# A change to a kernel

A Trainium2 kernel in Tile for eight cores. Each change is traced through the code before it is run; then its result is given, and at the end why.

## The inputs

From the reference program:

~~~python
D_MODEL = 1024
BATCH = 1
SEQ = 512
DEPTH = 2
CONV_WIDTH = 512
CONV_KSIZE = 3
ATTN_HEADS = 8
HEAD_DIM = 64
ATTN_WIDTH = ATTN_HEADS * HEAD_DIM
IDX_HEADS = 8
IDX_DIM = 64
INDEX_TOPK = 256
Q_BLOCK = 128
ROPE_THETA = 10000.0
POOL_WINDOWS = (2, 4, 8, 16)
POOL_GROUPS = 4
POOL_WIDTH = 512
POOL_GROUP_DIM = POOL_WIDTH // POOL_GROUPS
N_BRANCHES = 3
RMS_EPS = 1e-6
IN_SPLITS = (CONV_WIDTH, CONV_WIDTH, CONV_WIDTH, CONV_WIDTH,
             ATTN_WIDTH, ATTN_WIDTH, ATTN_WIDTH, ATTN_WIDTH,
             IDX_HEADS * IDX_DIM, IDX_DIM, IDX_HEADS,
             POOL_WIDTH, POOL_WIDTH,
             N_BRANCHES * D_MODEL)
IN_WIDTH = 4 * CONV_WIDTH + 4 * ATTN_WIDTH + IDX_HEADS * IDX_DIM + IDX_DIM + IDX_HEADS + 2 * POOL_WIDTH + N_BRANCHES * D_MODEL
kernel_name = "hybrid_gated_conv_dsa_pool_trunk"
_drawn_inputs = setup_float32
def setup_float32(seed: int = 0) -> dict:
    key = jax.random.key(0)
    ks = jax.random.split(key, 13)
    f32 = jnp.float32
    L = DEPTH
    return {
        "x": jax.random.normal(ks[0], (BATCH, SEQ, D_MODEL), f32),
        "norm_g": 1.0 + 0.1 * jax.random.normal(ks[1], (L, D_MODEL), f32),
        "w_in": jax.random.normal(ks[2], (L, D_MODEL, IN_WIDTH), f32) * D_MODEL ** -0.5,
        "conv_w": jax.random.normal(ks[3], (L, CONV_KSIZE, CONV_WIDTH), f32) * CONV_KSIZE ** -0.5,
        "w_out_conv": jax.random.normal(ks[4], (L, CONV_WIDTH, D_MODEL), f32) * CONV_WIDTH ** -0.5,
        "q_norm_g": 1.0 + 0.1 * jax.random.normal(ks[5], (L, HEAD_DIM), f32),
        "k_norm_g": 1.0 + 0.1 * jax.random.normal(ks[6], (L, HEAD_DIM), f32),
        "w_out_attn": jax.random.normal(ks[7], (L, ATTN_WIDTH, D_MODEL), f32) * ATTN_WIDTH ** -0.5,
        "pool_w": jax.random.normal(ks[8], (L, POOL_GROUPS, POOL_GROUP_DIM, POOL_GROUP_DIM), f32) * POOL_GROUP_DIM ** -0.5,
        "pool_scale": 1.0 + 0.1 * jax.random.normal(ks[9], (L, POOL_WIDTH), f32),
        "w_out_pool": jax.random.normal(ks[10], (L, POOL_WIDTH, D_MODEL), f32) * POOL_WIDTH ** -0.5,
        "w_o": jax.random.normal(ks[11], (L, D_MODEL, D_MODEL), f32) * D_MODEL ** -0.5,
    }
def setup_float32(seed=0):
    import zlib
    import numpy as np
    out = dict(_drawn_inputs(seed))
    spreads = {}
    factors = {'q_norm_g': 6.33, 'k_norm_g': 7.092}
    for name, (base, spread) in spreads.items():
        noise = np.random.default_rng([zlib.crc32(name.encode()), seed]).standard_normal(out[name].shape)
        drawn = base * np.exp(spread * noise) if base else spread * noise
        out[name] = __import__('jax').numpy.asarray(drawn.astype(out[name].dtype))
    for name, factor in factors.items():
        out[name] = (out[name] * factor).astype(out[name].dtype)
    return out
def setup_inputs():
    return {k: jnp.asarray(v).astype(jnp.bfloat16) for k, v in setup_float32(0).items()}
~~~

## The kernel

This version passes the check below.

~~~python
from contextlib import nullcontext
import math
import numpy as np
import ml_dtypes
from concourse import mybir
import concourse.bass as bass
from concourse.libnrt import CoreAddress, logical_to_physical_core_id, get_dma_mask_from_physical as mask
A = mybir.AluOpType
F = mybir.ActivationFunctionType
X = mybir.AxisListType
bf = mybir.dt.bfloat16
f16 = mybir.dt.float16
f32 = mybir.dt.float32
f8 = mybir.dt.float16
G = [list(range(8))]
NEG = -1e30
def input_shard_spec():
    return {"x": (None, ("core_a", "core_b", "hbm"), None)}
def _tables():
    inv = 1.0 / (10000.0 ** (np.arange(0, 64, 2, dtype=np.float32) / np.float32(64)))
    ang = np.arange(512, dtype=np.float32)[:, None] * inv[None, :].astype(np.float32)
    c, s = np.cos(ang).T, np.sin(ang).T
    C = np.concatenate([c, c, c, c], 0).astype(np.float32)
    S = np.concatenate([-s, s, -s, s], 0).astype(np.float32)
    t = np.arange(512)
    mask = np.zeros((8, 128, 256), ml_dtypes.bfloat16)
    for r in range(8):
        q = r * 64 + np.arange(64)
        for a in range(2):
            mask[r, 64 * a:64 * a + 64] = np.where(t[None, 256 * a:256 * a + 256] <= q[:, None], 0.0, NEG)
    band = np.zeros((8, 128, 272), np.float16)
    tp = np.arange(128)
    for r in range(8):
        w = (2, 4, 8, 16)[r // 2]
        d = tp[None, :] - tp[:, None]
        inw = (d >= 0) & (d < w)
        cnt = np.minimum(tp + 1, w).astype(np.float64)
        band[r, :, 0:128] = inw / cnt[None, :] - (d == 0)
        band[r, :, 128:256] = inw / float(w) - (d == 0)
        d2 = np.arange(16)[None, :] + 128 - tp[:, None]
        band[r, :, 256:272] = (d2 < w) / float(w)
    tm = lambda z: np.ascontiguousarray(z[:64].T.reshape(4, 128, 64).transpose(1, 0, 2)).astype(np.float32)
    rope = np.ascontiguousarray(np.concatenate([tm(C)[:, :, 0:32], tm(S)], 2))
    core = np.concatenate([C.reshape(128, 8, 64).transpose(1, 0, 2), S.reshape(128, 8, 64).transpose(1, 0, 2)], 2)
    return np.ascontiguousarray(core).astype(np.float32), np.eye(128).astype(ml_dtypes.bfloat16), band, rope, mask
def kernel(tc, ins, outs):
    nc = tc.nc
    out = outs[0]
    core, ident, band, rope, causal = _tables()
    dident = nc.inline_tensor(ident, name="tabident")
    dcore = nc.inline_tensor(core, name="tabcore")
    dband = nc.inline_tensor(band, name="tabband")
    dmask = nc.inline_tensor(causal, name="tabmask")
    drope = nc.inline_tensor(rope, name="tabrope")
    pid = nc.sync.partition_id()
    w_in = [ins["w_in"][l].rearrange("(k p) n -> p k n", p=128) for l in range(2)]
    with tc.sbuf_pool(name="cst", bufs=1) as K, tc.sbuf_pool(name="wts", bufs=1) as W, \
            tc.sbuf_pool(name="act", bufs=1) as P, tc.sbuf_pool(name="tmp", bufs=1) as T, \
            tc.psum_pool(name="psc", bufs=4) as QS, tc.psum_pool(name="ppj", bufs=4) as QP:
        def ld(shape, src, dt, name, pool=K):
            t = pool.tile(shape, dt, name=name)
            nc.sync.dma_start(out=t[:], in_=src)
            return t
        def exchange(dst, src, stream, behind=None, **pat):
            slots = 20 if not opened else 1
            opened.append(stream)
            with (tc.issue_after(behind.ins) if behind is not None else nullcontext()), tc.collective(replica_groups=G, shared_outs=[dst], sems=slots, stream=f"{stream}{len(opened)}") as cc:
                r = cc.sems[-1]
                inc = cc.remote_dma_broadcast_einops(dst, src, remote_sem=r, **pat)
                trig.append(cc.triggers[-1])
                return cc.wait_inc(r, inc, acquire=[dst])
        mhalf = K.tile([128, 8], f32, name="mhalf")
        nc.vector.memset(mhalf[:], -0.5)
        warmed = T.tile([128, 1], f32, name="warmed")
        nc.scalar.activation(out=warmed[:], in_=mhalf[:, 0:1], func=F.Square)
        hh = P.tile([128, 8, 64], f16, name="hh")
        nc.vector.memset(hh[:], 0.0)
        ones = K.tile([128, 1], f32, name="ones")
        nc.vector.memset(ones[:], 1.0)
        idb = K.tile([128, 128], bf, name="idb")
        nc.scalar.dma_start(out=idb[:], in_=dident[:, :])
        x_own = K.tile([64, 1024], bf, name="x_own", tag="xown")
        nc.sync.dma_start(out=x_own[:], in_=ins["x"][0])
        stg0 = K.tile([16, 128], bf, name="stg0")
        nc.scalar.dma_start(out=stg0[:], in_=ins["norm_g"][:, :].rearrange("l (k p) -> (l k) p", p=128))
        pid_act = nc.scalar.partition_id()
        tb = K.tile([128, 128], f32, name="tb")
        nc.scalar.dma_start(out=tb[:], in_=dcore[bass.ds(pid_act, 1)].rearrange("a p f -> (a p) f"))
        gnr = K.tile([1, 2, 2, 64], bf, name="gnr")
        onesb = K.tile([1, 128], bf, name="onesb")
        nc.vector.memset(onesb[:], 1.0)
        Co, So = tb[:, 0:64], tb[:, 64:128]
        cmt = K.tile([128, 256], bf, name="cmt")
        cmask = cmt[:]
        idt = K.tile([128, 128], f32, name="idt")
        nc.gpsimd.tensor_copy(idt[:], idb[:])
        permt = K.tile([128, 128], f32, name="permt")
        hv2 = lambda z: z.rearrange("p (g h d) -> p g h d", g=2, h=2)
        nc.gpsimd.tensor_copy(hv2(permt[:]), hv2(idt[:])[:, :, ::-1, :])
        selt = K.tile([128, 2, 64], f16, name="selt")
        stg = K.tile([32, 128], bf, name="stg")
        nc.vector.memset(stg[:], 0.0)
        gnb = K.tile([128, 2, 2, 64], bf, name="gnb")
        chain = []
        opened = []
        trig = []
        gate = [None]
        deep = [3]
        def stream(dst, src):
            depth = deep[0]
            d = nc.sync.dma_start(out=dst, in_=src)
            if len(chain) >= depth:
                after(d, chain[-depth])
            if gate[0] is not None:
                after(d, gate[0])
                gate[0] = None
            chain.append(d)
        def after(d, e):
            tc.add_manual_dep(d.ins, e.ins.name, mybir.DependencyInfo(mybir.DependencyClass.Sync, mybir.DependencyReason.DATA), reason="pace")
        wl = [{}, {}]
        half = nc.sync.snap(pid % 2)
        grp = nc.sync.snap(pid // 2)
        def load(l, *names):
            w, wi = wl[l], w_in[l]
            def piece(t, lo, start, n, k0=0, k1=8):
                src = wi[:, k0:k1, start:start + n] if isinstance(start, int) else wi[:, k0:k1, bass.ds(start, n)]
                stream(t[:, k0:k1, lo:lo + n], src)
            for nm in names:
                if nm == "idx":
                    w["ikw"] = W.tile([128, 8, 72], bf, name=f"wikw{l}")
                    w["idx"] = W.tile([128, 8, 512], bf, name=f"widx{l}", tag="widxA" if l == 0 else "widxB")
                    w["ikr"] = W.tile([128, 8, 2, 64], bf, name=f"wikr{l}", tag="wikr")
                    piece(w["ikw"], 0, 4608, 72)
                    for k, k1 in ((0, 2), (2, 4), (4, 6), (6, 8)) if l == 0 else ((0, 2), (2, 4), (4, 8)):
                        piece(w["idx"], 0, 4096, 512, k, k1)
                elif nm in ("kq", "cA", "cB", "ag"):
                    w[nm] = W.tile([128, 8, 128], bf, name=f"w{nm}{l}")
                    for i, c in enumerate({"kq": (2560, 2048), "cA": (512, 0), "cB": (1024, 1536), "ag": (3584, 5192)}[nm]):
                        piece(w[nm], 64 * i, pid * 64 + c, 64)
                elif nm == "uv":
                    w["uv"] = W.tile([128, 8, 192], bf, name=f"wuv{l}")
                    piece(w["uv"], 0, grp * 128 + 4680, 128)
                elif nm == "v":
                    piece(w["uv"], 128, pid * 64 + 3072, 64)
                elif nm == "mg":
                    w["mg"] = W.tile([128, 8, 384], bf, name=f"wmg{l}")
                    piece(w["mg"], 0, pid * 384 + 5704, 384)
                elif nm == "pw":
                    w["pw"] = W.tile([128, 64], bf, name=f"wpw{l}")
                    stream(w["pw"][:], ins["pool_w"][l, bass.ds(grp, 1), :, bass.ds(half * 64, 64)].rearrange("g c d -> (g c) d"))
                else:
                    key = {"oc": "w_out_conv", "op": "w_out_pool", "oa": "w_out_attn", "oa2": "w_out_attn"}.get(nm, "w_o")
                    lo, hi = {"wo": (0, l), "wo2": (l, 7), "wo3": (7, 8), "oa": (0, 3 + l), "oa2": (3, 4)}.get(nm, (0, 4))
                    if key == "w_o":
                        src = ins[key][l].rearrange("(k p) n -> p k n", p=128)
                    else:
                        src = ins[key][l].rearrange("(p k) n -> p k n", k=4)
                    if nm == "wo2" and not l:
                        w["wo"] = W.tile([128, 8, 1024], bf, name="wwo")
                    elif lo == 0:
                        w[nm] = W.tile([128, 8 if nm == "wo" else 4, 1024], bf, name=f"w{nm}")
                    for k in range(lo, hi):
                        stream(w[nm[:2]][:, k], src[:, k])
        def rotate(l):
            eng = nc.gpsimd
            src, dst = wl[l]["ikw"][:, :, 0:64], wl[l]["ikr"]
            eng.tensor_copy(dst[:, :, 0, :], src)
            eng.tensor_copy(dst[:, :, 1, :].rearrange("p k (h d) -> p k h d", h=2), src.rearrange("p k (h d) -> p k h d", h=2)[:, :, ::-1, :])
        deep[0] = 11
        load(0, "idx")
        load(0, "kq")
        stream(cmt[:], dmask[bass.ds(pid, 1)].rearrange("a p f -> (a p) f"))
        ropet = K.tile([128, 4, 96], f32, name="ropet")
        stream(ropet[:], drope[:, :, :])
        for i, key in enumerate(("k_norm_g", "q_norm_g")):
            nc.sync.dma_start(out=gnr[:, :, i, :], in_=ins[key][:, :].unsqueeze(0))
        bandt = K.tile([128, 272], f16, name="bandt")
        def small_tables():
            nc.sync.dma_start(out=stg[18:24, 0:64], in_=ins["conv_w"][:, :, bass.ds(pid * 64, 64)].rearrange("l j c -> (l j) c"))
            nc.sync.dma_start(out=stg[24:26, 64:128], in_=ins["pool_scale"][:, bass.ds(pid * 64, 64)])
            nc.sync.dma_start(out=bandt[:], in_=dband[bass.ds(pid, 1)].rearrange("a p f -> (a p) f"))
        jt = QS.tile([128, 512], f32, name="sc")
        def keep(n, pt, src=hh):
            for _ in range(n):
                nc.tensor.matmul(pt[:], src[:, 0:2, :].rearrange("p a b -> p (a b)"), src[:].rearrange("p a b -> p (a b)"), start=True, stop=True)
        fl = lambda z: z.rearrange("p a b -> p (a b)")
        keep(6, jt)
        gt = K.tile([128, 32], f32, name="gt")
        xT = K.tile([128, 8, 64], f32, name="xT0")
        rotate(0)
        id16 = K.tile([128, 128], f16, name="id16")
        id2 = K.tile([128, 128], f16, name="id2")
        idh = K.tile([128, 128], f16, name="idh")
        def idents():
            nc.gpsimd.tensor_scalar(out=id16[:], in0=idt[:], scalar1=0.5, scalar2=None, op0=A.mult)
            nc.gpsimd.tensor_scalar(out=id2[:], in0=idt[:], scalar1=2.0, scalar2=None, op0=A.mult)
            for a in range(2):
                nc.gpsimd.tensor_scalar(out=selt[:, a, :], in0=idt[:, 64 * a:64 * a + 64], scalar1=1024.0, scalar2=None, op0=A.mult)
            nc.gpsimd.tensor_copy(idh[:], idt[:])
        def tables0():
            pg2 = QP.tile([128, 32], bf, name="pj")
            nc.tensor.transpose(pg2[:], stg[:], idb[0:32, 0:32])
            nc.scalar.activation(out=gt[:, 16:32], in_=pg2[:, 16:32], func=F.Copy, scale=0.5)
            for i in range(6):
                nc.scalar.activation(out=cdiag[:, i, :], in_=idt[0:64, 0:64], func=F.Copy, scale=gt[0:64, 18 + i:19 + i])
        def tables(l):
            nc.gpsimd.tensor_scalar(out=gnb[:, l, 1, :], in0=gnb[:, l, 1, :], scalar1=0.125, scalar2=None, op0=A.mult)
            for i in range(2):
                nc.gpsimd.tensor_tensor(out=rg[:, l, 0, :, i, :].rearrange("p b (h d) -> p b h d", h=2), in0=ropet[:, :, 0:32].unsqueeze(2).to_broadcast([128, 4, 2, 32]), in1=gnb[:, l, i, :].rearrange("p (h d) -> p h d", h=2).unsqueeze(1).to_broadcast([128, 4, 2, 32]), op=A.mult)
                gr = gnb[:, l, i, :].rearrange("p (h d) -> p h d", h=2)[:, ::-1, :]
                nc.gpsimd.tensor_tensor(out=rg[:, l, 1, :, i, :].rearrange("p b (h d) -> p b h d", h=2), in0=ropet[:, :, 32:96].rearrange("p b (h d) -> p b h d", h=2), in1=gr.unsqueeze(1).to_broadcast([128, 4, 2, 32]), op=A.mult)
        rg = K.tile([128, 2, 2, 4, 2, 64], f32, name="rg")
        cdiag = K.tile([64, 6, 64], f16, name="cdiag")
        def layer(l, xT):
            w = wl[l]
            last = l == 1
            xg = T.tile([128, 8, 64], f32, name="xg", tag="f", bufs=6)
            xh = P.tile([128, 8, 64], f16, name="xh")
            xl = P.tile([128, 8, 64], f16, name="xl")
            hs = [slice(0, 4), slice(4, 8)]
            gl = gt[:, l * 8:l * 8 + 8]
            jt2 = QS.tile([128, 512], f32, name="sc")
            if not last:
                px = QP.tile([128, 8, 64], bf, name="pj")
                for k in range(8):
                    nc.tensor.transpose(px[:, k, :], x_own[:, k * 128:(k + 1) * 128], idb[0:64, 0:64])
                pg = QP.tile([128, 16], bf, name="pj")
                nc.tensor.transpose(pg[:], stg0[:], idb[0:16, 0:16])
                nc.vector.tensor_copy(gt[:, 0:16], pg[:])
            ssum = T.tile([64, 1], f32, name="ssum")
            if last:
                sq = T.tile([128, 8, 64], f32, name="sq", tag="f", bufs=6)
                pst = QP.tile([64, 1], f32, name="pj")
                for h in hs:
                    nc.scalar.activation(out=sq[:, h], in_=xT[:, h], func=F.Square)
                keep(2, jt2)
                for k in range(8):
                    nc.tensor.matmul(pst[:], sq[:, k, :], ones[:], start=k == 0, stop=k == 7)
            else:
                pst = ssum
                sq = T.tile([64, 1024], bf, name="sq", tag="f", bufs=6)
                nc.scalar.activation(out=sq[:], in_=x_own[:], func=F.Square, accum_out=ssum[:])
            ms = T.tile([64, 1], f32, name="ms")
            rs = T.tile([64, 1], f32, name="rs")
            def rstd():
                nc.vector.tensor_scalar(out=ms[:], in0=pst[:], scalar1=1.0 / 1024, scalar2=1e-6, op0=A.mult, op1=A.add)
                nc.gpsimd.tensor_tensor(out=rs[:], in0=ms[:], in1=mhalf[0:64, 0:1], op=A.pow)
            for h in hs:
                nc.vector.tensor_tensor(out=xg[:, h], in0=(xT if last else px)[:, h], in1=gl[:, h].unsqueeze(2).to_broadcast([128, 4, 64]), op=A.mult)
            for h in hs:
                nc.scalar.copy(out=xh[:, h], in_=xg[:, h])
            if not last:
                nc.scalar.copy(out=xT[:], in_=px[:])
                rstd()
            for n, h in enumerate(hs):
                nc.vector.tensor_tensor(out=xl[:, h], in0=xg[:, h], in1=xh[:, h], op=A.subtract)
                if last and not n:
                    rstd()
            if not last:
                keep(4, jt2)
            wx = w["idx"]
            pik = QP.tile([128, 64], f32, name="pj")
            for n, hx in enumerate((xh, xl)):
                for k in range(8):
                    nc.tensor.matmul(pik[:], w["ikr"][:, k].rearrange("p a d -> p (a d)"), hx[:, k, :], start=n + k == 0, stop=n + k == 8)
            k1 = T.tile([64, 64], f32, name="k1")
            nc.vector.tensor_tensor(out=k1[:], in0=pik[0:64, :], in1=Co[0:64, :], op=A.mult)
            k2 = T.tile([64, 64], f32, name="k2")
            nc.vector.tensor_tensor(out=k2[:], in0=pik[64:128, :], in1=So[64:128, :], op=A.mult)
            nc.vector.tensor_tensor(out=k1[:], in0=k1[:], in1=k2[:], op=A.add)
            pis = [QS.tile([128, 2, 64], f32, name="sc") for _ in range(2)]
            p32 = T.tile([128, 4, 64], f32, name="p32")
            piw = QP.tile([128, 8], f32, name="pj")
            prs = QP.tile([128, 64], f32, name="pj")
            def iproj(ks, j2):
                for k in ks:
                    for j in range(2):
                        for n, hx in enumerate((xh, xl)):
                            c = (2 * j2 + j) * 128
                            nc.tensor.matmul(pis[j2][:, j, :], wx[:, k, c:c + 128], hx[:, k, :], start=k + j + n == 0, stop=k + j + n == 9)
            def iweights(n):
                hx = (xh, xl)[n]
                for k in range(8):
                    for par in range(2):
                        nc.tensor.matmul(piw[64 * par:64 * par + 64, :], hx[:, k, :], w["ikw"][:, k, 64:72], start=n + k == 0, stop=n + k == 8)
            if last:
                iproj(range(2), 0)
            nc.tensor.matmul(prs[:], rs[:].to_broadcast([64, 128]), idt[0:64, 0:64], start=True, stop=True)
            prots = [None, None]
            def prot(hf):
                jj = slice(2 * hf, 2 * hf + 2)
                prots[hf] = QS.tile([128, 2, 64], f32, name="sc")
                nc.scalar.copy(out=p32[:, jj], in_=pis[hf][:])
                nc.tensor.matmul(fl(prots[hf][:]), permt[:], fl(p32[:, jj]), start=True, stop=True)
            if last:
                iproj(range(2, 8), 0)
                iproj(range(4), 1)
                prot(0)
                iproj(range(4, 8), 1)
            else:
                for k in (0, 2, 4):
                    for j2 in range(2):
                        iproj((k, k + 1), j2)
                iproj((6, 7), 0)
                iproj((6, 7), 1)
                keep(1, jt2, xh)
            k3 = T.tile([128, 64], f32, name="k3")
            for a in range(2):
                nc.vector.tensor_tensor(out=k3[64 * a:64 * a + 64, :], in0=k1[:], in1=prs[64 * a:64 * a + 64, :], op=A.mult)
            ikx = P.tile([128, 2, 64], f16, name="ikx")
            nc.vector.tensor_copy(ikx[:, 0, :], k3[:])
            nc.vector.tensor_tensor(out=ikx[:, 1, :], in0=k3[:], in1=ikx[:, 0, :], op=A.subtract)
            IK = P.tile([128, 2, 8, 64], f16, name="IK")
            exchange(IK[:], ikx[:], "ik", repeat="R p c t -> S p c R t")
            gate[0] = nc.vector.tensor_tensor(out=hh[:], in0=xg[:], in1=prs[:].unsqueeze(1).to_broadcast([128, 8, 64]), op=A.mult)
            hT = P.tile([128, 8, 8, 64], f16, name="hT", tag="hT")
            exchange(hT[:], hh[:], "h", repeat="R p k t -> S p k R t")
            if last:
                deep[0] = 6
                load(1, "v", "ag", "pw", "cA", "cB", "mg", "oc", "op", "oa", "wo")
            else:
                deep[0] = 5
                deep[0] = 8
                load(0, "uv", "v", "pw", "ag")
                small_tables()
                load(0, "cA")
                deep[0] = 5
                load(0, "cB", "mg", "oc", "op", "oa")
                deep[0] = 3
            hTf = hT[:].rearrange("p k r t -> p k (r t)")
            if last:
                with tc.issue_after(trig[-1].ins):
                    xb = K.tile([128, 8, 64], f16, name="xb", tag="xown")
                    nc.gpsimd.tensor_copy(xb[:], xT[:])
                    nc.gpsimd.memset(OX, 0.0)
                    tables(1)
            if not last:
                with tc.issue_after(trig[-1].ins):
                    idents()
            t1 = T.tile([128, 4, 64], f32, name="t1")
            t2 = T.tile([128, 4, 64], f32, name="t2")
            iqx = P.tile([128, 2, 4, 64], f16, name="iqx")
            iwa = P.tile([128, 8], f32, name="iwa")
            def fold_t(ks, pt):
                for k in ks:
                    nc.tensor.transpose(pt[:, k, :], w["uv"][:, k, 0:128], idb[:])
                return pt
            def fold_c(pt):
                wuT = T.tile([128, 8, 128], bf, name="wuT", tag="f", bufs=6)
                for h in range(2):
                    nc.scalar.copy(out=wuT[:, 4 * h:4 * h + 4], in_=pt[:, 4 * h:4 * h + 4])
                return wuT
            put = QP.tile([128, 8, 128], bf, name="pj") if last else None
            bc = lambda z: z[:].unsqueeze(1).to_broadcast([128, 2, 64])
            js = [slice(0, 2), slice(2, 4)]
            if not last:
                for hf in range(2):
                    prot(hf)
                for n in range(2):
                    iweights(n)
            else:
                iweights(0)
                iweights(1)
                prot(1)
            nc.scalar.copy(out=iwa[:], in_=piw[:])
            V = lambda o, a, b, op: nc.vector.tensor_tensor(out=o, in0=a, in1=b, op=op)
            ja, jb = js
            V(t1[:, ja], p32[:, ja], bc(Co), A.mult)
            if not last:
                V(t1[:, jb], p32[:, jb], bc(Co), A.mult)
            V(t2[:, ja], prots[0][:], bc(So), A.mult)
            V(iqx[:, 0, ja], t1[:, ja], t2[:, ja], A.add)
            if not last:
                V(t2[:, jb], prots[1][:], bc(So), A.mult)
            V(t1[:, ja], t1[:, ja], iqx[:, 0, ja], A.subtract)
            if last:
                V(t1[:, jb], p32[:, jb], bc(Co), A.mult)
                V(iqx[:, 1, ja], t1[:, ja], t2[:, ja], A.add)
                V(t2[:, jb], prots[1][:], bc(So), A.mult)
            V(iqx[:, 0, jb], t1[:, jb], t2[:, jb], A.add)
            if not last:
                V(iqx[:, 1, ja], t1[:, ja], t2[:, ja], A.add)
            V(t1[:, jb], t1[:, jb], iqx[:, 0, jb], A.subtract)
            if not last:
                V(iqx[:, 1, jb], t1[:, jb], t2[:, jb], A.add)
            accs = [cmask, None]
            for h in range(8):
                j, r0 = h // 2, 64 * (h % 2)
                ps = QS.tile([128, 256], f32, name="sc")
                for n, (a, b) in enumerate(((0, 0), (0, 1), (1, 0))):
                    for g in range(2):
                        nc.tensor.matmul(ps[64 * g:64 * g + 64, :], iqx[r0:r0 + 64, a, j, :], IK[r0:r0 + 64, b, 4 * g:4 * g + 4].rearrange("p r t -> p (r t)"), start=n == 0, stop=n == 2)
                rl = T.tile([128, 256], f32, name="rl", bufs=3)
                nc.scalar.activation(out=rl[:], in_=ps[:], func=F.Relu)
                nacc = T.tile([128, 256], f32, name=f"acc{h % 2}", bufs=2)
                if accs[h % 2] is None:
                    nc.vector.tensor_scalar(out=nacc[:], in0=rl[:], scalar1=iwa[:, h:h + 1], scalar2=None, op0=A.mult)
                else:
                    nc.vector.scalar_tensor_tensor(out=nacc[:], in0=rl[:], scalar=iwa[:, h:h + 1], in1=accs[h % 2], op0=A.mult, op1=A.add)
                accs[h % 2] = nacc[:]
                if last and h == 0:
                    V(iqx[:, 1, jb], t1[:, jb], t2[:, jb], A.add)
                if last and h == 3:
                    fold_t(range(8), put)
                if not last and h == 3:
                    pgn = QP.tile([128, 256], f32, name="pj")
                    nc.tensor.matmul(pgn[:], onesb[:], gnr[:].rearrange("p l i d -> p (l i d)"), start=True, stop=True)
                    nc.scalar.copy(out=gnb[:].rearrange("p l i d -> p (l i d)"), in_=pgn[:])
                    with tc.issue_after(trig[-1].ins):
                        tables(0)
            sco = P.tile([128, 256], f32, name="sco")
            nc.vector.tensor_tensor(out=sco[:], in0=accs[0], in1=accs[1], op=A.add)
            wk = T.tile([128, 256], f32, name="wk")
            top = T.tile([128, 128], f32, name="top")
            cur = sco
            for i in range(16):
                nc.vector.max(out=top[:, 8 * i:8 * i + 8], in_=cur[:])
                if i < 15:
                    nc.vector.match_replace(out=wk[:], in_to_replace=top[:, 8 * i:8 * i + 8], in_values=cur[:], imm_value=-3e38)
                    cur = wk
            mx = T.tile([64, 128], f32, name="mx")
            nc.vector.scalar_tensor_tensor(out=mx[:], in0=top[0:64, :], scalar=-1e29, in1=top[64:128, ::-1], op0=A.max, op1=A.max)
            thr = T.tile([128, 1], f32, name="thr")
            for a in range(2):
                nc.vector.tensor_reduce(out=thr[64 * a:64 * a + 64, :], in_=mx[:], axis=X.X, op=A.min)
            mb = P.tile([128, 256], f16, name="mb")
            mbi = nc.vector.tensor_scalar(out=mb[:], in0=sco[:], scalar1=thr[:], scalar2=-28672.0, op0=A.is_lt, op1=A.mult)
            def proj(nm, c0=0, ks=range(8), pt=None):
                if pt is None:
                    pt = QP.tile([128, 512], f32, name="pj")
                for k in ks:
                    nc.tensor.matmul(pt[:], w[nm][:, k, c0:c0 + 128], hTf[:, k, :], start=k == 0, stop=k == 7)
                return pt
            pk = QP.tile([128, 4, 2, 64], f32, name="pj")
            for i in range(4):
                for k in range(8):
                    nc.tensor.matmul(fl(pk[:, i]), hTf[:, k, 128 * i:128 * i + 128], w["kq"][:, k, :], start=k == 0, stop=k == 7)
            wuT = fold_c(put) if last else None
            kqs = T.tile([128, 4, 2, 64], f32, name="kqs", tag="f", bufs=6)
            nc.scalar.copy(out=kqs[:], in_=pk[:])
            mss = T.tile([128, 4, 2], f32, name="mss")
            junk = T.tile([128, 64], f32, name="junk")
            wuT = wuT or fold_c(fold_t(range(8), QP.tile([128, 8, 128], bf, name="pj")))
            wpp = W.tile([128, 8, 64], f16, name="wpp")
            vus = [P.tile([128, 4, 64], f16, name=f"vu{a}") for a in range(2)]
            def vu(a):
                pv = QP.tile([128, 4, 64], f32, name="pj")
                for i in range(4):
                    for k in range(8):
                        nc.tensor.matmul(pv[:, i, :], hTf[:, k, 128 * i:128 * i + 128], wpp[:, k, :] if a else w["uv"][:, k, 128:192], start=k == 0, stop=k == 7)
                nc.scalar.copy(out=vus[a][:], in_=pv[:])
            vu(0)
            pwp = QP.tile([128, 8, 64], f32, name="pj")
            for k in range(8):
                nc.tensor.matmul(pwp[:, k, :], wuT[:, k, :], w["pw"][:], start=True, stop=True)
            nc.scalar.copy(out=wpp[:], in_=pwp[:])
            for i in range(4):
                for b in range(2):
                    nc.scalar.activation(out=junk[:], in_=kqs[:, i, b, :], func=F.Square, accum_out=mss[:, i, b:b + 1])
            pa = proj("ag")
            ms2 = T.tile([128, 4, 2], f32, name="ms2")
            nc.gpsimd.tensor_scalar(out=ms2[:], in0=mss[:], scalar1=1.0 / 64, scalar2=1e-6, op0=A.mult, op1=A.add)
            rss = T.tile([128, 4, 2], f32, name="rss")
            nc.gpsimd.tensor_tensor(out=fl(rss[:]), in0=fl(ms2[:]), in1=mhalf[:], op=A.pow)
            u1 = T.tile([128, 4, 2, 64], f32, name="u1", tag="f", bufs=6)
            nc.gpsimd.tensor_tensor(out=u1[:], in0=kqs[:], in1=rg[:, l, 0], op=A.mult)
            u2 = T.tile([128, 4, 2, 64], f32, name="u2", tag="f", bufs=6)
            hv = lambda z: z.rearrange("p b a (h d) -> p (b a) h d", h=2)
            nc.gpsimd.tensor_tensor(out=hv(u2[:]), in0=hv(kqs[:])[:, :, ::-1, :], in1=hv(rg[:, l, 1]), op=A.mult)
            nc.gpsimd.tensor_tensor(out=u1[:], in0=u1[:], in1=u2[:], op=A.add)
            nc.gpsimd.tensor_tensor(out=u1[:], in0=u1[:], in1=rss[:].unsqueeze(3).to_broadcast([128, 4, 2, 64]), op=A.mult)
            kqx = T.tile([128, 4, 5, 64], f16, name="kqx")
            ta = T.tile([128, 512], f16, name="ta")
            nc.scalar.activation(out=ta[:], in_=pa[:], func=F.Tanh, scale=0.5)
            pas = T.tile([128, 512], f16, name="pas")
            nc.scalar.copy(out=pas[:], in_=pa[:])
            nc.scalar.activation(out=ta[:], in_=ta[:], func=F.Copy, bias=1.0)
            vu(1)
            pA = proj("cA")
            if not last:
                tables0()
            pB = proj("cB")
            pm = QP.tile([128, 512], f32, name="pj")
            for i in range(4):
                nc.tensor.matmul(pm[64:128, 128 * i:128 * i + 128], vus[1][:, i, :], bandt[:, 0:128] if i == 0 else bandt[:, 128:256], start=True, stop=i == 0)
                if i:
                    nc.tensor.matmul(pm[64:128, 128 * i:128 * i + 16], vus[1][:, i - 1, :], bandt[:, 256:272], start=False, stop=True)
            pms = T.tile([128, 512], f16, name="pms")
            nc.scalar.copy(out=kqx[:, :, 0:4:2, :], in_=u1[:])
            nc.gpsimd.tensor_tensor(out=kqx[:, :, 4:2:-1, :], in0=u1[:], in1=kqx[:, :, 0:4:2, :], op=A.subtract)
            nc.scalar.copy(out=kqx[:, :, 1, :], in_=u1[:, :, 0, :])
            nc.scalar.activation(out=pms[64:128, :], in_=pm[64:128, :], func=F.Copy, scale=gt[64:128, 24 + l:25 + l])
            sg = T.tile([128, 512], f16, name="sg")
            nc.gpsimd.tensor_tensor(out=sg[:], in0=ta[:], in1=pas[:], op=A.mult)
            yc = P.tile([128, 512], f16, name="yc")
            yci = nc.gpsimd.tensor_tensor(out=yc[64:128, :], in0=pms[64:128, :], in1=sg[64:128, :], op=A.mult)
            YC = P.tile([128, 4, 64], f16, name="YC")
            exchange(YC[:], yc[64:128, :], "yc", behind=yci, rearrange="R (b k) (S t) -> S (R b) k t", sizes={"b": 16})
            cA = T.tile([128, 512], f32, name="cA", tag="f", bufs=6)
            nc.scalar.copy(out=cA[:], in_=pA[:])
            mgs = [P.tile([128, 512], f16, name=f"mg{b}") for b in range(3)]
            def mgt(b, pt):
                nc.scalar.activation(out=mgs[b][:], in_=pt[:], func=F.Tanh, scale=0.5)
            pmg0 = proj("mg", 0)
            pkT = QP.tile([128, 2, 512], f16, name="pj")
            pkL = QP.tile([64, 512], f16, name="pj")
            for i in range(4):
                for a in range(2):
                    nc.tensor.transpose(pkT[:, a, 128 * i:128 * i + 128], kqx[:, i, 2 * a:2 * a + 2, :].rearrange("p a d -> p (a d)"), idh[:])
            for i in range(4):
                nc.tensor.transpose(pkL[:, 128 * i:128 * i + 128], kqx[:, i, 4, :], idh[:])
            kqT = P.tile([128, 2, 512], f16, name="kqT")
            klT = P.tile([64, 512], f16, name="klT")
            cB = T.tile([128, 512], f32, name="cB", tag="f", bufs=6)
            nc.scalar.copy(out=cB[:], in_=pB[:])
            tg = T.tile([128, 512], f16, name="tg")
            nc.scalar.activation(out=tg[64:128, :], in_=pB[64:128, :], func=F.Tanh, scale=0.5)
            nc.scalar.activation(out=tg[64:128, :], in_=tg[64:128, :], func=F.Copy, bias=1.0)
            mgt(0, pmg0)
            nc.scalar.copy(out=kqT[:], in_=pkT[:])
            nc.scalar.copy(out=klT[:], in_=pkL[:])
            z = T.tile([128, 514], f16, name="z")
            nc.gpsimd.memset(z[:, 0:2], 0.0)
            nc.gpsimd.tensor_tensor(out=z[:, 2:514], in0=cA[:], in1=cB[:], op=A.mult)
            gb = T.tile([64, 512], f16, name="gb")
            gbi = nc.gpsimd.tensor_tensor(out=gb[:], in0=tg[64:128, :], in1=z[64:128, 2:514], op=A.mult)
            MG = P.tile([128, 8, 3, 64], f16, name="MG")
            MGq = MG[:].rearrange("p r j t -> p (r j t)")
            def mgx(b, behind):
                exchange(MG[:, :, b, :], mgs[b][:], f"mg{b}", behind=behind, rearrange="R p (S t) -> S p R t")
            MB = P.tile([128, 8, 256], f16, name="MB")
            gate[0] = mbi
            deep[0] = 3
            exchange(MB[:], mb[:], "mb", behind=gbi, repeat="R p f -> S p R f")
            load(l, *(("wo2",) if last else ("oa2", "wo2")))
            pmg2 = proj("mg", 256)
            pc = QP.tile([64, 512], f32, name="pj")
            for j in range(3):
                nc.tensor.matmul(pc[:], cdiag[:, 3 * l + j, :], z[0:64, j:j + 512], start=j == 0, stop=j == 2)
            pcs = T.tile([64, 512], f16, name="pcs")
            nc.scalar.copy(out=pcs[:], in_=pc[:])
            ya = P.tile([64, 512], f16, name="ya")
            yai = nc.gpsimd.tensor_tensor(out=ya[:], in0=pcs[:], in1=gb[:], op=A.mult)
            YA = P.tile([128, 4, 64], f16, name="YA")
            exchange(YA[:], ya[:], "ya", behind=yai, rearrange="R (b k) (S t) -> S (R b) k t", sizes={"b": 16})
            mgx(0, yai)
            pss = {}
            order = (3, 2, 1, 0)
            for i in order:
                n = 128 * (i + 1)
                pss[i] = QS.tile([128, 512], f32, name="sc")
                nc.tensor.matmul(pss[i][:, 0:n], kqT[:, 1, 128 * i:128 * i + 128], kqT[:, 0, 0:n], start=True, stop=False)
            for i in order:
                n = 128 * (i + 1)
                nc.tensor.matmul(pss[i][:, 0:n], kqT[0:64, 1, 128 * i:128 * i + 128], klT[:, 0:n], start=False, stop=False)
            pmg1 = QP.tile([128, 512], f32, name="pj")
            fill = iter(range(8))
            def mg1(n):
                for _ in range(n):
                    k = next(fill)
                    nc.tensor.matmul(pmg1[:], w["mg"][:, k, 128:256], hTf[:, k, :], start=k == 0, stop=k == 7)
            pre = 3 if last else 0
            mg1(pre)
            for i in order:
                n = 128 * (i + 1)
                for par in range(2):
                    for a in range((n + 255) // 256):
                        c1 = min(256, n - 256 * a)
                        nc.tensor.matmul(pss[i][64 * par:64 * par + 64, 256 * a:256 * a + c1], selt[:, a, :], MB[:, 2 * i + par, 0:c1], start=False, stop=256 * (a + 1) >= n)
            mgt(2, pmg2)
            mgx(2, yai)
            nms, pes, rsums, ptl, pTs = {}, {}, {}, {}, {}
            def amax(i):
                n = 128 * (i + 1)
                nms[i] = T.tile([128, 1], f32, name="nm", bufs=4)
                nc.vector.tensor_reduce(out=nms[i][:], in_=pss[i][:, 0:n], axis=X.X, op=A.max, negate=True)
                pes[i] = T.tile([128, n], f16, name=f"pe{i}")
                rsums[i] = T.tile([128, 1], f32, name="rsum", bufs=4)
                nc.scalar.activation(out=pes[i][:], in_=pss[i][:, 0:n], func=F.Exp, bias=nms[i][:], scale=1.0, accum_out=rsums[i][:])
            def adiag(i):
                ri = T.tile([128, 1], f32, name="ri", bufs=4)
                nc.vector.reciprocal(ri[:], rsums[i][:])
                dg = T.tile([128, 128], f16, name="dg", bufs=4)
                nc.vector.tensor_scalar(out=dg[:], in0=id16[:], scalar1=ri[:], scalar2=None, op0=A.mult)
                pt = QP.tile([128, 4, 128], f32, name="pj") if i > 1 else QS.tile([128, 4, 128], f32, name="sc")
                ptl[i] = pt[:, 0:i + 1]
                for k in range(i + 1):
                    nc.tensor.matmul(ptl[i][:, k, :], pes[i][:, 128 * k:128 * k + 128], dg[:], start=True, stop=True)
            yo = P.tile([64, 512], f16, name="yo")
            def apv(i):
                c = slice(128 * i, 128 * i + 128)
                pv = QS.tile([64, 128], f32, name="sc")
                for k in range(i + 1):
                    nc.tensor.matmul(pv[:], vus[0][:, k, :], pTs[i][:, k, :], start=k == 0, stop=k == i)
                return nc.vector.tensor_tensor(out=yo[:, c], in0=pv[:], in1=sg[0:64, c], op=A.mult)
            def oproj(wt, y, d0, n):
                po = QP.tile([128, n, 64], f32, name="pj")
                for d in range(n):
                    for k in range(4):
                        nc.tensor.matmul(po[:, d, :], wt[:, k, 128 * (d0 + d):128 * (d0 + d) + 128], y[:, k, :], start=k == 0, stop=k == 3)
                return po
            def gated(b, po, mm, c):
                nc.vector.scalar_tensor_tensor(out=mm[:, c], in0=MGq[:, 512 * b:512 * b + 512][:, c], scalar=1.0, in1=fl(po[:]), op0=A.add, op1=A.mult)
            def tcopy(i, copy=nc.scalar.copy):
                pTs[i] = T.tile([128, i + 1, 128], f16, name=f"pT{i}")
                copy(out=pTs[i][:], in_=ptl[i])
            for i in order:
                amax(i)
            mg1(6 - pre)
            pos2 = [oproj(w["op"], YC, 0, 4)] if last else []
            adiag(3)
            mg1(1)
            adiag(2)
            mg1(1)
            tcopy(3)
            adiag(1)
            adiag(0)
            tcopy(2, nc.vector.tensor_copy)
            tcopy(1)
            tcopy(0, nc.vector.tensor_copy)
            mgt(1, pmg1)
            mgx(1, yai)
            for i in order:
                gate[0] = apv(i)
            YB = P.tile([128, 4, 64], f16, name="YB")
            exchange(YB[:], yo[:], "yb", rearrange="R (b k) (S t) -> S (R b) k t", sizes={"b": 16})
            deep[0] = 6
            load(l, "wo3")
            if not last:
                load(1, "idx", "uv", "kq")
            mms = [T.tile([128, 512], f16, name=f"mm{b}", tag="f", bufs=6) for b in range(3)]
            mer = T.tile([128, 512], f16, name="mac", tag="f", bufs=6)
            mrg = T.tile([128, 8, 64], f16, name="mrg", tag="pooled")
            cs = [slice(0, 256), slice(256, 512)]
            pos2 = [pos2[hf] if hf < len(pos2) else oproj(w["op"], YC, 4 * hf, 4) for hf in range(2)]
            def merge(eng, out_t, a, b, c):
                return eng.tensor_tensor(out=out_t[:, c], in0=a[:, c], in1=b[:, c], op=A.add)
            mrgf = fl(mrg[:])
            pos = [oproj(w["oc"], YA, 4 * hf, 4) for hf in range(2)]
            if last:
                pws = [QS.tile([128, 256], f32, name="sc") for _ in range(2)]
            def residual(g):
                for k in range(2):
                    for hf in range(2):
                        nc.tensor.matmul(pws[g][64 * hf:64 * hf + 64, 128 * k:128 * k + 128], xb[:, 4 * hf + 2 * g + k, :], id2[:], start=k == 0, stop=False)
            for hf, c in enumerate(cs):
                gated(2, pos2[hf], mms[2], c)
                gated(0, pos[hf], mms[0], c)
                mri = merge(nc.gpsimd, mer, mms[0], mms[2], c)
            if not last:
                with tc.issue_after(mri.ins):
                    rotate(1)
            pos = [oproj(w["oa"], YB, 4 * hf, 4) for hf in range(2)]
            qs = [slice(0, 128), slice(128, 256)]
            for c in qs:
                nc.vector.scalar_tensor_tensor(out=mms[1][:, c], in0=MGq[:, 512:1024][:, c], scalar=1.0, in1=fl(pos[0][:])[:, c], op0=A.add, op1=A.mult)
            for c in qs:
                merge(nc.vector, mrgf, mms[1], mer, c)
            gated(1, pos[1], mms[1], cs[1])
            merge(nc.vector, mrgf, mms[1], mer, cs[1])
            if not last:
                xn = K.tile([128, 8, 64], f32, name="xT1")
                pws = [QP.tile([128, 4, 64], f32, name="pj") for _ in range(2)]
                for kh in range(2):
                    for dh in range(2):
                        for k in range(4 * kh, 4 * kh + 4):
                            for d in range(4):
                                nc.tensor.matmul(pws[dh][:, d, :], w["wo"][:, k, 512 * dh + 128 * d:512 * dh + 128 * d + 128], mrg[:, k, :], start=k + d == 0, stop=k + d == 10)
                for dh in range(2):
                    nc.vector.scalar_tensor_tensor(out=xn[:, 4 * dh:4 * dh + 4], in0=pws[dh][:], scalar=0.5, in1=xT[:, 4 * dh:4 * dh + 4], op0=A.mult, op1=A.add)
                return xn
            xo = P.tile([128, 2, 256], bf, name="xo")
            residual(0)
            residual(1)
            for g in range(2):
                for k in range(8):
                    for hf in range(2):
                        c = 512 * hf + 256 * g
                        nc.tensor.matmul(pws[g][64 * hf:64 * hf + 64, :], mrg[:, k, :], w["wo"][:, k, c:c + 256], start=False, stop=k == 7)
                nc.scalar.activation(out=xo[:, g], in_=pws[g][:], func=F.Copy, scale=0.5)
            return xo
        def finish(xo):
            with tc.collective(replica_groups=G, shared_outs=[OX[:, :, 1:8]], sems=2, stream="out") as cc:
                for arm in tc.SwitchCoreId([ET.Pool], n=128):
                    rank = arm.logical % 8
                    if not rank:
                        cc.wait_entry_barrier(synchronizes=[])
                        total = 0
                        for r in range(1, 8):
                            total += mask(phys(arm, r), phys(arm, 0)).bit_count()
                        for g in range(2):
                            cc.wait_inc(cc.sems[g], total, acquire=[OX[:, g, 1:8]])
                        continue
                    to = phys(arm, 0)
                    pa = CoreAddress.from_physical(to)
                    for g in range(2):
                        cc.remote_dma(OX[:, g, rank, :], xo[:, g], remote_sem=cc.sems[g], pid=pa.pnc, routing_id=pa.rid, dma_engine_mask=mask(phys(arm, rank), to))
            ov = out[0].rearrange("(r t) (h c) -> h t r c", t=64, h=2)
            for g in range(2):
                nc.vector.tensor_copy(OX[:, g, 0, :], xo[:, g])
            for g in range(2):
                for hf in range(2):
                    nc.sync.dma_start(out=ov[hf][:, :, 256 * g:256 * g + 256], in_=OX[64 * hf:64 * hf + 64, g])
        def phys(arm, r):
            return logical_to_physical_core_id(arm.logical - arm.logical % 8 + r, arm.node_id_4)
        ET = mybir.EngineType
        with tc.manual_schedule(engines={ET.PE, ET.DVE, ET.Activation, ET.SP}):
            x1 = layer(0, xT)
            OXt = W.tile([128, 8, 512], bf, name="OX", tag="widxA")
            OX = OXt[:].rearrange("p a b -> p (a b)").rearrange("p (g r c) -> p g r c", g=2, r=8)
            xo = layer(1, x1)
        finish(xo)
~~~

## The check

Each version is built for the chip and then run in the instruction-level simulator with its race detector on. The run must end, and the outputs must be finite and agree with the reference within bounds. A version can fail by a data race, a semaphore race, a deadlock, NaN or inf, wrong values, a read of memory that it has not written, or a refusal by the build. The simulator fills memory that was never written with NaN and refuses most reads of bytes that still belong to an earlier tile. Tile gives a tile its slot at its first write; tiles of one tag take their slots in the order in which the code first writes them, while other ready work may be reordered; a deadlock over slots is found when the kernel is built. The race detector takes semaphore waits and drains, with what follows from them, as order. Queue order serves between TensorE's matmuls and transposes, except in the row-tile case below; on another engine it does not order a compute instruction's write after an earlier compute instruction's read, whatever the distance. It also counts as data races, when nothing orders them, two engines on one PSUM bank and 32-partition quadrant, reads included; two matmuls from different row tiles of one tiling mode into one bank and quadrant; and two Pool instructions in which different Q7 cores both read or both write the same 16 partitions, the cores being counted from each operand's start partition. A wait on an engine's compute instruction covers its earlier compute instructions. Most reads of SBUF or PSUM bytes last written under another tensor's name are refused, padding included.

## Change 1, to the kernel above

~~~diff
--- before.py
+++ after.py
@@ -62,7 +62,7 @@
             nc.sync.dma_start(out=t[:], in_=src)
             return t
         def exchange(dst, src, stream, behind=None, **pat):
-            slots = 20 if not opened else 1
+            slots = 22 if not opened else 1
             opened.append(stream)
             with (tc.issue_after(behind.ins) if behind is not None else nullcontext()), tc.collective(replica_groups=G, shared_outs=[dst], sems=slots, stream=f"{stream}{len(opened)}") as cc:
                 r = cc.sems[-1]
@@ -531,7 +531,8 @@
             MB = P.tile([128, 8, 256], f16, name="MB")
             gate[0] = mbi
             deep[0] = 3
-            exchange(MB[:], mb[:], "mb", behind=gbi, repeat="R p f -> S p R f")
+            for a in range(2):
+                exchange(MB[64 * a:64 * a + 64], mb[64 * a:64 * a + 64, :], f"mb{a}", behind=gbi, repeat="R p f -> S p R f")
             load(l, *(("wo2",) if last else ("oa2", "wo2")))
             pmg2 = proj("mg", 256)
             pc = QP.tile([64, 512], f32, name="pj")
@@ -545,7 +546,7 @@
             exchange(YA[:], ya[:], "ya", behind=yai, rearrange="R (b k) (S t) -> S (R b) k t", sizes={"b": 16})
             mgx(0, yai)
             pss = {}
-            order = (3, 2, 1, 0)
+            order = (1, 0, 3, 2)
             for i in order:
                 n = 128 * (i + 1)
                 pss[i] = QS.tile([128, 512], f32, name="sc")
@@ -559,14 +560,13 @@
                 for _ in range(n):
                     k = next(fill)
                     nc.tensor.matmul(pmg1[:], w["mg"][:, k, 128:256], hTf[:, k, :], start=k == 0, stop=k == 7)
-            pre = 3 if last else 0
-            mg1(pre)
-            for i in order:
-                n = 128 * (i + 1)
-                for par in range(2):
-                    for a in range((n + 255) // 256):
-                        c1 = min(256, n - 256 * a)
-                        nc.tensor.matmul(pss[i][64 * par:64 * par + 64, 256 * a:256 * a + c1], selt[:, a, :], MB[:, 2 * i + par, 0:c1], start=False, stop=256 * (a + 1) >= n)
+            pre = 1 if last else 0
+            for a in range(2):
+                mg1(pre)
+                for i in order[2 * a:] if a else order:
+                    c1 = min(256, 128 * (i + 1) - 256 * a)
+                    for par in range(2):
+                        nc.tensor.matmul(pss[i][64 * par:64 * par + 64, 256 * a:256 * a + c1], selt[64 * a:64 * a + 64, a, :], MB[64 * a:64 * a + 64, 2 * i + par, 0:c1], start=False, stop=a == i // 2)
             mgt(2, pmg2)
             mgx(2, yai)
             nms, pes, rsums, ptl, pTs = {}, {}, {}, {}, {}
@@ -606,18 +606,18 @@
                 copy(out=pTs[i][:], in_=ptl[i])
             for i in order:
                 amax(i)
-            mg1(6 - pre)
+            mg1(6 - 2 * pre)
             pos2 = [oproj(w["op"], YC, 0, 4)] if last else []
+            adiag(1)
+            adiag(0)
+            mg1(1)
             adiag(3)
             mg1(1)
             adiag(2)
-            mg1(1)
+            tcopy(1)
             tcopy(3)
-            adiag(1)
-            adiag(0)
+            tcopy(0, nc.vector.tensor_copy)
             tcopy(2, nc.vector.tensor_copy)
-            tcopy(1)
-            tcopy(0, nc.vector.tensor_copy)
             mgt(1, pmg1)
             mgx(1, yai)
             for i in order:
~~~

### Trace

1. The diff, hunk by hunk.
   - `exchange`: the first collective reserves 22 semaphores, not 20.
   - `MB`: one exchange becomes two, over partitions 0-63 and 64-127 of `mb` and `MB`.
   - `order` becomes (1, 0, 3, 2). It sets the first writes of the `pss` tiles (tag "sc", 4 bufs) and all later loops over it.
   - Mask loop: `a` becomes outer, with operands cut to `selt[64 * a:64 * a + 64, a, :]` and `MB[64 * a:64 * a + 64, ...]`. K drops from 128 to 64, `pre` changes, and `stop` becomes `a == i // 2`.
   - Tail: `mg1(6 - 2 * pre)`, and the `adiag`/`tcopy` calls are reordered.

2. Are 22 semaphores the right count? Exchanges per layer were ik, h, yc, mb, ya, mg0, mg2, mg1, yb: 9, so 18 over two layers. `finish` takes `sems=2`, giving 20, the old constant. With ten per layer the sum is 20 + 2 = 22. Each later exchange takes its own slot, and the stream names "mb0..", "mb1.." also carry `len(opened)`. This count closes.

3. Are the bytes of the two half exchanges written before they are sent and read? `mbi` writes all 128 partitions of `mb` in one instruction, and both exchanges read parts of that tile. Each receiver gets `MB[64a:64a+64, r, 0:256]` from each r, and `wait_inc(..., acquire=[dst])` acquires exactly that half. The mask matmul of a reads `MB[64 * a:64 * a + 64, 2 * i + par, 0:c1]`, which lies inside the acquired half. Both halves lie behind `gbi`, as the whole did. No unwritten byte appears.

4. Are the values preserved? `selt[:, a, :]` is 1024 times columns 64a..64a+63 of the identity, so its only nonzero rows are 64a..64a+63. Cutting K to those rows leaves a 64×64 scaled identity, and the dropped products were with zero. Widths: i=1, a=0 gives min(256, 256) = 256; i=0 gives 128; i=3 gives 256 then 256; i=2 gives 256 then 384-256 = 128. `order[2:]` is (3, 2), exactly the i with a second half. `stop` falls at a=0 for i in {0, 1} and at a=1 for {2, 3}. Arithmetic agrees.

5. Are the new operands legal? `selt` and `MB` both start at partition 0 or 64, fp16, and the output starts at partition 0 or 64. The Trainium skill's TensorE page takes the row tile from the start of the operands and the column tile from the start of the output. So the tile positions are (0, 0), (0, 64), (64, 0), (64, 64) in a 64×64 mode. All are legal by start.

6. Those positions raise another question: do two row tiles meet in one PSUM bank and quadrant? A `pss[i]` tile is [128, 512] fp32, 2048 bytes per partition, a single bank. Layer 0 has `pre = 0`, so the PE stream is:
   - a=0: i=1 par 0, 1; i=0 par 0, 1; i=3 par 0, 1; i=2 par 0, 1, all row tile 0;
   - a=1: i=3 par 0, 1; i=2 par 0, 1, all row tile 64.

   For i=3, par 0: the a=0 matmul writes columns 0:256 of partitions 0-63, and the a=1 matmul writes columns 256:512 of the same partitions. Bank and quadrants 0 and 1 are shared. Par 1 shares quadrants 2 and 3; i=2 repeats the pattern in its own bank. The columns are disjoint, but the rule goes by bank × quadrant.

7. Does anything order the pair? Both are TensorE instructions, and queue order does not serve across row tiles. The Trainium skill's PSUM page says different row tiles may not access one bank at once, leaves synchronization to software, and reports an error or wrong sums when they do. A wait that covers the a=0 matmul, or an explicit drain, would be needed on PE before the a=1 matmul.
   - The wait that a=1 gains is the arrival of `MB[64:128]`. Its source is `mb`, written by `mbi` before any mask matmul, and remote cores' copies of the same; nothing in it follows from a=0.
   - `selt` was written early by Pool.
   - The first reader of `pss[3]` is `amax(3)`, after both.
   - `mg1(0)` issues nothing in layer 0.

   Tile's bank tracking gives two TensorE instructions within one tensor queue order only, and the remedy of a tile per row tile is not used here. The pair stands unordered.

8. Was the hazard present before? Formerly `selt[:, a, :]` had K=128, so all mask matmuls used the full row span and queue order sufficed. The preceding `kqT[0:64, ...]` matmuls have K=64 with 128 output partitions, another tiling mode. The indexer scores do use row tiles 0 and 64 (`iqx[r0:r0 + 64]`), but each head h has its own `ps` tile, so no bank is shared live. The mixed bank is new.

9. Layer 1 has `pre = 1`, so one full-array `pmg1` matmul stands between the a=0 and a=1 groups. Whether that full-height matmul orders the row tiles is not shown. The layer 0 sequence has no such matmul, so the finding does not depend on it.

10. Do slots and counts in the tail hold? Layer 0 `mg1`: 0+0+6+1+1 = 8. Layer 1: 1+1+4+1+1 = 8, matching `range(8)`. QS: `pss` 1, 0, 3, 2 fill four slots; `adiag(1)` and `adiag(0)` take the slots of `pss[1]` and `pss[0]` after their `amax`; `apv(1)` and `apv(0)` take those of `pss[3]` and `pss[2]`; `apv(3)` and `apv(2)` take those of `ptl[1]` and `ptl[0]`, copied out by then. QP in layer 1 holds `pmg1`, `pos2[0]`, `ptl[3]` and `ptl[2]`: four of four. No cycle forms, and each `tcopy` follows its `adiag`.

11. Weighing: semaphore count, values, acquisition and slots close. The open fault is in layer 0's mask loop, where row tile 0 and row tile 64 write the bank of `pss[3]`, and then that of `pss[2]`, with queue order alone between them. It arises on every schedule, because PE follows the written order and no wait returns to it. The forecast is a data race report on PSUM, before any output can be compared.

Verdict before the run: it fails with a data race (chance of passing: 8 in 100).

### Result

The version failed with a data race.

~~~text
concourse.bass_interp.WorkerRaceCondition: Worker process crashed during simulation: 8 (exit code 1)
Worker 8 raised bass_rust.PsumBankConflict: PSUM bank conflict (core 7): PE WRITE(sc_863) and the earlier PE WRITE(sc_863) both use PSUM bank 0, partitions 0-31, and nothing orders them: the earlier instruction is PE instruction #741 and engine PE is only synchronized with PE instructions through #693. PSUM collision: two Tensor Engine matmuls from different row tiles (stationary operands at SBUF partitions 0 and 64, tiling mode 64x64) write the same PSUM bank quadrant (partitions 0-63 and 0-63) without ordering. The PE array runs different row tiles of one tiling mode concurrently; on trn2 th [cut]
Prior Instruction I-876 :  PE Matmult out=[dt.float32@sc_863_set:[[512, 64], [1, 256]]] in=[dt.float16@MB_811_set+1536:[[2048, 64], [1, 256]], dt.float16@selt_140_set:[[128, 64], [1, 64]]] start_tensor_calc=False stop_tensor_calc=False tile_size=(64, 64) tile_position=(0, 0) ldweights=False  layer=timed_kernel
Current Instruction I-880 :  PE Matmult wait:S[DMAHOSTGEN3_88]>=64 out=[dt.float32@sc_863_set+256:[[512, 64], [1, 256]]] in=[dt.float16@MB_811_set+132608:[[2048, 64], [1, 256]], dt.float16@selt_140_set+8256:[[128, 64], [1, 64]]] start_tensor_calc=False stop_tensor_calc=True tile_size=(64, 64) tile_position=(64, 0) ldweights=False  layer=timed_kernel
Prior Instruction Traceback:
File "kernel.py", line 708, in kernel
x1 = layer(0, xT)
File "kernel.py", line 569, in layer
nc.tensor.matmul(pss[i][64 * par:64 * par + 64, 256 * a:256 * a + c1], selt[64 * a:64 * a + 64, a, :], MB[64 * a:64 * a + 64, 2 * i + par, 0:c1], start=False, stop=a == i // 2)
~~~

## Trying a fix

Steps 6 and 7 found this fault. Instruction #741 (I-876) is the a=0 matmul into `sc_863`, with `tile_position=(0, 0)`. I-880 is its a=1 partner at (64, 0). The wait printed on it, `S[DMAHOSTGEN3_88]>=64`, does not cover #741: PE is synchronized only through #693.

~~~diff
--- before.py
+++ after.py
@@ -567,5 +567,5 @@
                     c1 = min(256, 128 * (i + 1) - 256 * a)
                     for par in range(2):
-                        nc.tensor.matmul(pss[i][64 * par:64 * par + 64, 256 * a:256 * a + c1], selt[64 * a:64 * a + 64, a, :], MB[64 * a:64 * a + 64, 2 * i + par, 0:c1], start=False, stop=a == i // 2)
+                        nc.tensor.matmul(pss[i][64 * par:64 * par + 64, 256 * a:256 * a + c1], selt[0:64 * a + 64, a, :], MB[0:64 * a + 64, 2 * i + par, 0:c1], start=False, stop=a == i // 2)
             mgt(2, pmg2)
             mgx(2, yai)
~~~

Both groups now start at partition 0: K is 64 for a=0 and 128 for a=1, so no matmul occupies row tile 64 and queue order serves. Rows 0-63 of `selt[:, 1, :]` are zero and meet finite, received `MB` rows. The first group still needs only the first half. Slots and 22 semaphores stay unchanged. The remaining risk is a fault of the split exchanges or reordered tail that the early stop hid. Chance of passing: 88 in 100.

The patched version passed the check.

The pass confirms that the mask loop no longer triggers the report; the patched version was not run on a chip. The patch cures the fault and keeps the split exchange and the new order. It gives up the shorter contraction of a=1. "no matmul occupies row tile 64" is inexact: K=128 spans rows 64-127 too, as one full-height tile. A separate PSUM tile per row tile is another remedy and was not tried: the four "sc" slots already hold `pss`, and `amax` reads each row's scores from one tile.

## Why change 1 failed

The rule is in the check's text and the Trainium skill's PSUM page: queue order does not order two TensorE matmuls from different row tiles of one tiling mode into one PSUM bank and quadrant, disjoint columns included. Before the change, the mask matmuls' K=128 kept them all in one full-height row tile.

The hazard is real on trn2: that page measured error 1004 at 4 or more fp32 columns, and these write 256. Whether this pair, with three matmuls between, overlaps on a chip was not run.

The trace in hindsight. Steps 6 and 7 decided it, and they hold: they name `pss[3]`, the two row tiles, partitions 0-63 and the lack of any wait back to PE. Step 5's 64×64 mode and tile positions match the message.

The patched version keeps the count of 22, the split exchange and the new order, so the doubts closed in steps 2, 3 and 10 are settled for the simulator. The race on `pss[2]` follows from the same lines but is not named by the run. Step 9's question about layer 1 stays open, since the patched version no longer poses it. No second fault showed.

To carry over. When matmuls take operands that start at different SBUF partitions, as after a change that narrows their contraction rows, check whether two in different row tiles of one tiling mode write the same PSUM bank and quadrant, disjoint columns included, and whether anything other than PE queue order separates them.
